# A change to a kernel

A Trainium2 kernel in Tile. Each change is traced through the code before it is run; then its result is given, and at the end why.

## The inputs

From the reference program:

~~~python
D_MODEL = 1024
BATCH = 1
SEQ = 512
DEPTH = 1
GLA_HEADS = 4
GLA_DK = 128
GLA_DV = 256
GLA_GATE_RANK = 16
GLA_TAU = 16.0
GLA_CHUNK = 64
NSA_HEADS = 8
NSA_GROUPS = 2
NSA_REP = NSA_HEADS // NSA_GROUPS
NSA_DH = 64
NSA_CMP_LEN = 32
NSA_CMP_STRIDE = 16
NSA_SLC_LEN = 64
NSA_N_SEL = 16
NSA_WINDOW = 512
NSA_Q_BLOCK = 128
D_FF = 2816
RMS_EPS = 1e-6
NEG = -1e30
GLA_QK_W = GLA_HEADS * GLA_DK
GLA_V_W = GLA_HEADS * GLA_DV
NSA_Q_W = NSA_HEADS * NSA_DH
NSA_KV_W = NSA_GROUPS * NSA_DH
NSA_GATE_W = NSA_HEADS * 3
IN_SPLITS = (GLA_QK_W, GLA_QK_W, GLA_V_W, GLA_V_W, GLA_GATE_RANK,
             NSA_Q_W, NSA_KV_W, NSA_KV_W, NSA_KV_W, NSA_KV_W, NSA_KV_W, NSA_KV_W,
             NSA_GATE_W, D_MODEL, D_MODEL)
IN_WIDTH = 4 * GLA_QK_W // 2 + 2 * GLA_V_W + GLA_GATE_RANK + NSA_Q_W + 6 * NSA_KV_W + NSA_GATE_W + 2 * D_MODEL
kernel_name = 'gla_nsa_hybrid_block'
_drawn_inputs = setup_inputs
def setup_inputs(seed: int = 0) -> dict:
    key = jax.random.key(seed)
    ks = jax.random.split(key, 24)
    f32 = jnp.float32
    def normal(k, shape, fan_in):
        return jax.random.normal(k, shape, f32) * (fan_in ** -0.5)
    def gain(k, shape):
        return 1.0 + 0.1 * jax.random.normal(k, shape, f32)
    Ld = DEPTH
    return {
        'x': jax.random.normal(ks[0], (BATCH, SEQ, D_MODEL), f32),
        'norm_mix_pre': gain(ks[1], (Ld, D_MODEL)),
        'norm_mix_post': gain(ks[2], (Ld, D_MODEL)),
        'norm_ffn_pre': gain(ks[3], (Ld, D_MODEL)),
        'norm_ffn_post': gain(ks[4], (Ld, D_MODEL)),
        'w_in': normal(ks[5], (Ld, D_MODEL, IN_WIDTH), D_MODEL),
        'gla_w_alpha2': normal(ks[6], (Ld, GLA_GATE_RANK, GLA_QK_W), GLA_GATE_RANK),
        'gla_b_alpha': 0.1 * jax.random.normal(ks[7], (Ld, GLA_QK_W), f32),
        'gla_norm_g': gain(ks[8], (Ld, GLA_DV)),
        'nsa_cmp_pe_k': 0.1 * jax.random.normal(ks[9], (Ld, NSA_CMP_LEN, NSA_DH), f32),
        'nsa_cmp_w1_k': normal(ks[10], (Ld, NSA_CMP_LEN * NSA_DH, NSA_DH), NSA_CMP_LEN * NSA_DH),
        'nsa_cmp_w2_k': normal(ks[11], (Ld, NSA_DH, NSA_DH), NSA_DH),
        'nsa_cmp_pe_v': 0.1 * jax.random.normal(ks[12], (Ld, NSA_CMP_LEN, NSA_DH), f32),
        'nsa_cmp_w1_v': normal(ks[13], (Ld, NSA_CMP_LEN * NSA_DH, NSA_DH), NSA_CMP_LEN * NSA_DH),
        'nsa_cmp_w2_v': normal(ks[14], (Ld, NSA_DH, NSA_DH), NSA_DH),
        'w_proj_gla': normal(ks[15], (Ld, GLA_V_W, D_MODEL), GLA_V_W),
        'w_proj_nsa': normal(ks[16], (Ld, NSA_Q_W, D_MODEL), NSA_Q_W),
        'w_out': normal(ks[17], (Ld, D_MODEL, D_MODEL), D_MODEL),
        'w_ffn_gate': normal(ks[18], (Ld, D_MODEL, D_FF), D_MODEL),
        'w_ffn_up': normal(ks[19], (Ld, D_MODEL, D_FF), D_MODEL),
        'w_ffn_down': normal(ks[20], (Ld, D_FF, D_MODEL), D_FF),
    }
def setup_inputs(seed=0):
    import zlib
    import numpy as np
    out = dict(_drawn_inputs(seed))
    spreads = {}
    factors = {'nsa_cmp_pe_k': 8.0}
    for name, (base, spread) in spreads.items():
        noise = np.random.default_rng([zlib.crc32(name.encode()), seed]).standard_normal(out[name].shape)
        drawn = base * np.exp(spread * noise) if base else spread * noise
        out[name] = jnp.asarray(drawn.astype(out[name].dtype))
    for name, factor in factors.items():
        out[name] = (out[name] * factor).astype(out[name].dtype)
    return out
~~~

## The kernel

This version passes the check below.

~~~python
from contextlib import ExitStack
import concourse.bass as bass
import concourse.tile as tile
from concourse import mybir
from concourse._compat import with_exitstack
from concourse.masks import make_identity
F32 = mybir.dt.float32
F32R = mybir.dt.float32r
U8 = mybir.dt.uint8
AF = mybir.ActivationFunctionType
OP = mybir.AluOpType
AX = mybir.AxisListType
PSUM = bass.MemoryType.PSUM
S = 512
D = 1024
KD = D // 128
NT = S // 128
EPS = 1e-6
HG = 4
HN = 8
DFF = 2816
KF = DFF // 128
NEG = -1e30
TOKW = 1320
TG = 440
QSCALE = 128.0 ** -0.5
NPRE = 6
T_GQ, T_GK, T_NQ, T_KV, T_R, T_MA, T_MB = 0, 4, 8, 12, 16, 24, 32
class Stream:
    def __init__(self, nc, pool, ahead):
        self.nc, self.pool, self.ahead = nc, pool, ahead
        self.src, self.done, self.pos, self.made = [], {}, 0, 0
    def plan(self, ap, cols):
        self.src.append((ap, cols))
    def _make(self, i):
        ap, cols = self.src[i]
        raw = self.pool.tile([128, 1024], F32, tag="wraw", bufs=3, name="wraw")
        self.nc.sync.dma_start(raw[:, :cols], ap)
        hi = self.pool.tile([128, 1024], F32R, tag="whi", bufs=2, name="whi")
        lo = self.pool.tile([128, 1024], F32R, tag="wlo", bufs=2, name="wlo")
        self.nc.scalar.copy(hi[:, :cols], raw[:, :cols])
        self.nc.vector.tensor_tensor(out=lo[:, :cols], in0=raw[:, :cols],
                                     in1=hi[:, :cols].bitcast(F32), op=OP.subtract)
        self.done[i] = (hi, lo)
    def next(self):
        upto = min(self.pos + 1 + self.ahead, len(self.src))
        while self.made < upto:
            self._make(self.made)
            self.made += 1
        r = self.done.pop(self.pos)
        self.pos += 1
        return r
def weave(main, side):
    n, m = len(main), len(side)
    j = 0
    for i, f in enumerate(main):
        f()
        while j < m and (j + 1) * n <= (i + 1) * m:
            side[j]()
            j += 1
    while j < m:
        side[j]()
        j += 1
@with_exitstack
def hybrid_block_kernel(ctx: ExitStack, tc: tile.TileContext, I, outT):
    nc = tc.nc
    act, dve, pool, pe = nc.scalar, nc.vector, nc.gpsimd, nc.tensor
    base = ctx.enter_context(tc.tile_pool(name="base", bufs=1))
    wts = ctx.enter_context(tc.tile_pool(name="wts", bufs=1))
    psum = ctx.enter_context(tc.tile_pool(name="psum", bufs=1, space=PSUM))
    def bank(tag):
        return psum.tile([128, 512], F32, tag=tag, bufs=2, name="ps_" + tag)
    ident = base.tile([128, 128], F32, name="ident")
    make_identity(nc, ident)
    ones = base.tile([128, 128], F32, name="ones")
    dve.memset(ones, 1.0)
    mhalf = base.tile([128, 16], F32, name="mhalf")
    dve.memset(mhalf, -0.5)
    eps4 = base.tile([128, 1], F32, name="eps4")
    dve.memset(eps4, 4.0 * EPS)
    def param(name, shape):
        t = base.tile(shape, F32, name="c_" + name)
        pool.dma_start(t, I[name])
        return t
    vecs = param("vecs", [128, 4 * KD + HG + 2])
    g_pre, g_post = vecs[:, 0:8], vecs[:, 8:16]
    g_fpre, g_fpost = vecs[:, 16:24], vecs[:, 24:32]
    b_alpha, g_gla = vecs[:, 32:36], vecs[:, 36:38]
    triu = param("triu", [128, 128])
    tril_neg = param("tril_neg", [128, 128])
    w_a2 = param("w_alpha2", [16, 512])
    hT = base.tile([128, KD, S], F32R, name="hT_hi")
    hTl = base.tile([128, KD, S], F32R, name="hT_lo")
    rb_x = base.tile([128, S], F32, name="rb_x")
    rs_x = base.tile([128, NT], F32, name="rs_x")
    st = Stream(nc, wts, 1)
    for g in range(3):
        for c in range(4):
            st.plan(I["w_tok"][g, :, c * 2 * TG:(c + 1) * 2 * TG], 2 * TG)
    order_t = ([T_GK + i for i in range(4)] + [T_GQ + i for i in range(4)]
               + [T_R + i for i in range(8)] + [T_NQ + i for i in range(4)] + [T_KV + 2, T_KV + 3]
               + [T_KV, T_KV + 1])
    for n in order_t:
        st.plan(I["w_t"][n], 1024)
    for n in range(NPRE):
        st.plan(I["w_t"][T_MA + n], 1024)
        st.plan(I["w_t"][T_MB + n], 1024)
    for n in range(8):
        if n >= NPRE:
            st.plan(I["w_t"][T_MA + n], 1024)
            st.plan(I["w_t"][T_MB + n], 1024)
        st.plan(I["w_proj"][n, :, 0:1024], 1024)
        st.plan(I["w_proj"][n, :, 1024:1536], 512)
    for n in range(8):
        st.plan(I["w_out"][n], 1024)
    for n in range(KF):
        st.plan(I["w_gate"][n], 1024)
        st.plan(I["w_up"][n], 1024)
    for n in range(8):
        for k0, kn in ((0, 8), (8, 8), (16, 6)):
            st.plan(I["w_down"][n, :, k0 * 128:(k0 + kn) * 128], kn * 128)
    def prod(ps, w, xh, xl, k0, kn, ktot):
        wh, wl = w
        for kk in range(kn):
            k = k0 + kk
            c = slice(kk * 128, (kk + 1) * 128)
            pe.matmul(ps, wh[:, c], xh(k), start=(k == 0), stop=False)
            pe.matmul(ps, wh[:, c], xl(k), start=False, stop=False)
            pe.matmul(ps, wl[:, c], xh(k), start=False, stop=(k == ktot - 1))
    def hh(k):
        return hT[:, k, :]
    def hl(k):
        return hTl[:, k, :]
    def dense_h(tag):
        ps = bank(tag)
        prod(ps, st.next(), hh, hl, 0, KD, KD)
        return ps
    def split(hi, lo, src):
        act.copy(hi, src)
        dve.tensor_tensor(out=lo, in0=src, in1=hi.bitcast(F32), op=OP.subtract)
    def token_sums(acc, tag):
        ps = bank(tag)
        for i in range(NT):
            for a in range(len(acc)):
                pe.matmul(ps[:, i:i + 1], acc[a][:, i * 128:(i + 1) * 128], ones[:, 0:1],
                          start=(a == 0), stop=(a == len(acc) - 1))
        return ps
    def rsqrt_mean(out, ps, n, eps):
        dve.tensor_scalar(out=out, in0=ps, scalar1=1.0 / n, scalar2=eps, op0=OP.mult, op1=OP.add)
        pool.tensor_tensor(out=out, in0=out, in1=mhalf[:, 0:NT], op=OP.pow)
    def over_partitions(rs, tag):
        ps = bank(tag)
        for i in range(NT):
            pe.matmul(ps[:, i * 128:(i + 1) * 128], rs[:, i:i + 1].to_broadcast([128, 128]), ident,
                      start=True, stop=True)
        return ps
    p_in = tc.tile_pool(name="xin", bufs=1)
    xin = p_in.__enter__()
    acc_x = xin.tile([128, S], F32, name="acc_x")
    for k in range(KD):
        xt = xin.tile([128, S], F32, tag="xt", bufs=4, name="xt")
        act.dma_start(xt, I["xT"][k])
        act.activation(out=hT[:, k, :], in_=xt, func=AF.Copy, scale=g_pre[:, k:k + 1])
        dve.scalar_tensor_tensor(out=hTl[:, k, :], in0=xt, scalar=g_pre[:, k:k + 1],
                                 in1=hT[:, k, :].bitcast(F32), op0=OP.mult, op1=OP.subtract)
        if k == 0:
            act.activation(out=acc_x, in_=xt, func=AF.Square)
        else:
            sq = xin.tile([128, S], F32, tag="sqx", bufs=2, name="sqx")
            act.activation(out=sq, in_=xt, func=AF.Square)
            pool.tensor_tensor(out=acc_x, in0=acc_x, in1=sq, op=OP.add)
    p_mid = tc.tile_pool(name="mid", bufs=1)
    p_tok = tc.tile_pool(name="tokv", bufs=1)
    tags = [("mm", "mm", "sc", "sc"), ("tp", "tp", "acc", "acc"), ("mm", "mm", "sc", "sc")]
    for g in range(3):
        pss = [bank(t) for t in tags[g]]
        for c in range(4):
            wh, wl = st.next()
            for i in range(NT):
                t = slice(i * 128, (i + 1) * 128)
                for kk in range(2):
                    k = 2 * c + kk
                    w = slice(kk * TG, (kk + 1) * TG)
                    o = pss[i][:, 0:TG]
                    pe.matmul(o, hT[:, k, t], wh[:, w], start=(k == 0), stop=False)
                    pe.matmul(o, hTl[:, k, t], wh[:, w], start=False, stop=False)
                    pe.matmul(o, hT[:, k, t], wl[:, w], start=False, stop=(k == KD - 1))
        if g == 0:
            ps = token_sums([acc_x], "acc")
            rsqrt_mean(rs_x, ps[:, 0:NT], D, EPS)
            ps = over_partitions(rs_x, "acc")
            act.copy(rb_x, ps)
            p_in.__exit__(None, None, None)
            mid = p_mid.__enter__()
            ah = mid.tile([128, 8, S], F32R, name="gla_hi")
            al = mid.tile([128, 8, S], F32R, name="gla_lo")
            tokb = mid.tile([128, NT, TOKW - 1024], F32, name="tokb")
            tokv = p_tok.__enter__()
            tok = [tokv.tile([128, 1024], F32, name="tok%d" % i) for i in range(NT)]
        for i in range(NT):
            c0, c1 = g * TG, (g + 1) * TG
            if c0 < 1024:
                act.activation(out=tok[i][:, c0:min(c1, 1024)], in_=pss[i][:, 0:min(c1, 1024) - c0], func=AF.Copy,
                               scale=rs_x[:, i:i + 1])
            if c1 > 1024:
                act.activation(out=tokb[:, i, 0:c1 - 1024], in_=pss[i][:, 1024 - c0:TG], func=AF.Copy,
                               scale=rs_x[:, i:i + 1])
    C_VS, C_VW, C_GATE, C_A = 0, 128, 256, 280
    qst = [mid.tile([128, S], F32, name="qst%d" % i) for i in range(4)]
    kst = {b: mid.tile([128, S], F32, name="kst" + b) for b in "sw"}
    gq = [base.tile([128, S], F32, tag="b%d" % h, name="gq%d" % h) for h in range(HG)]
    gk = [base.tile([128, S], F32, tag="b%d" % (4 + h), name="gk%d" % h) for h in range(HG)]
    def proj(dst, scale=None):
        ps = dense_h("mm")
        if scale is None:
            dve.tensor_tensor(out=dst, in0=ps, in1=rb_x, op=OP.mult)
        else:
            dve.scalar_tensor_tensor(out=dst, in0=ps, scalar=scale, in1=rb_x, op0=OP.mult, op1=OP.mult)
    p_gt = tc.tile_pool(name="glat", bufs=1)
    gt = p_gt.__enter__()
    triu8 = gt.tile([128, 128], U8, name="triu8")
    dve.tensor_copy(triu8, triu)
    keep = gt.tile([128, 8, 64], F32, name="keep")
    pool.memset(keep, 1.0)
    pool.memset(keep[:, :, 0:1], 0.0)
    ghalf = gt.tile([128, 2], F32, name="ghalf")
    dve.tensor_scalar(out=ghalf, in0=g_gla, scalar1=0.5, scalar2=None, op0=OP.mult)
    lam = gt.tile([128, HG, S], F32, name="lam")
    ats = []
    for i in range(2):
        t = gt.tile([128, NT, 128], F32, name="at%d" % i)
        pool.memset(t, 0.0)
        ats.append(t)
    aT = gt.tile([16, S], F32, tag="e1", bufs=1, name="aT")
    def gates_gla():
        ps = bank("tp")
        for i in range(NT):
            pe.transpose(ps[0:16, i * 128:(i + 1) * 128], tokb[:, i, C_A:C_A + 16], ident)
        dve.tensor_copy(aT, ps[0:16, :])
        for h in range(HG):
            low = gt.tile([128, S], F32, tag="e2" if h % 2 else "dd", bufs=1, name="low")
            ps = bank("sc")
            pe.matmul(ps, w_a2[:, h * 128:(h + 1) * 128], aT, start=True, stop=True)
            act.activation(out=lam[:, h], in_=ps, func=AF.Abs, bias=b_alpha[:, h:h + 1])
            dve.tensor_scalar(out=low, in0=ps, scalar1=b_alpha[:, h:h + 1], scalar2=0.0,
                              op0=OP.add, op1=OP.min)
            act.activation(out=lam[:, h], in_=lam[:, h], func=AF.Exp, scale=-1.0)
            act.activation(out=lam[:, h], in_=lam[:, h], func=AF.Ln, bias=1.0)
            pool.tensor_tensor(out=low, in0=low, in1=lam[:, h], op=OP.subtract)
            dve.tensor_tensor_scan(out=lam[:, h], data0=keep.rearrange("p c t -> p (c t)"), data1=low,
                                   initial=0.0, op0=OP.mult, op1=OP.add)
    gst = {}
    def gla_prep(h):
        bb = lam[:, h].rearrange("p (c t) -> p c t", t=64)
        last = bb[:, :, 63:64]
        T = 1.0 / 16.0
        e1 = gt.tile([128, S], F32, tag="e1", bufs=1, name="e1")
        e2 = gt.tile([128, S], F32, tag="e2", bufs=1, name="e2")
        dd = gt.tile([128, 8, 64], F32, tag="dd", bufs=1, name="dd")
        el = gt.tile([128, 8], F32, tag="el", bufs=2, name="el")
        dec = gt.tile([128, 4], F32, tag="dec", bufs=2, name="dec")
        dve.tensor_tensor(out=dd, in0=last.to_broadcast([128, 8, 64]), in1=bb, op=OP.subtract)
        act.activation(out=e1, in_=lam[:, h], func=AF.Exp, scale=T)
        act.activation(out=e2, in_=lam[:, h], func=AF.Exp, scale=-T)
        act.activation(out=dd, in_=dd, func=AF.Exp, scale=T)
        act.activation(out=el, in_=last.rearrange("p c o -> p (c o)"), func=AF.Exp, scale=T)
        el2 = el.rearrange("p (n two) -> p n two", two=2)
        dve.tensor_tensor(out=dec, in0=el2[:, :, 0], in1=el2[:, :, 1], op=OP.mult)
        def par(t, s):
            return t.rearrange("p (n two t) -> p n two t", two=2, t=64)[:, :, s, :]
        ddf = dd.rearrange("p c t -> p (c t)")
        q3 = gt.tile([128, NT, 3, 64], F32, tag="gq3", bufs=2, name="gq3")
        ke = gt.tile([128, NT, 64], F32, tag="gke", bufs=1, name="gke")
        kx = gt.tile([128, NT, 2, 64], F32, tag="gkx", bufs=1, name="gkx")
        ku = gt.tile([128, NT, 2, 64], F32, tag="gku", bufs=1, name="gku")
        for s in range(2):
            dve.scalar_tensor_tensor(out=q3[:, :, 2 * s, :], in0=par(gq[h], s), scalar=QSCALE, in1=par(e1, s),
                                     op0=OP.mult, op1=OP.mult)
        pool.tensor_tensor(out=q3[:, :, 1, :], in0=q3[:, :, 2, :],
                           in1=el2[:, :, 0:1].to_broadcast([128, NT, 64]), op=OP.mult)
        pool.tensor_tensor(out=ke, in0=par(gk[h], 0), in1=par(e2, 0), op=OP.mult)
        pool.tensor_tensor(out=kx[:, :, 1, :], in0=par(gk[h], 1), in1=par(e2, 1), op=OP.mult)
        pool.tensor_tensor(out=kx[:, :, 0, :], in0=par(gk[h], 0), in1=par(ddf, 0), op=OP.mult)
        pool.tensor_tensor(out=ku[:, :, 1, :], in0=par(gk[h], 1), in1=par(ddf, 1), op=OP.mult)
        pool.tensor_tensor(out=ku[:, :, 0, :], in0=kx[:, :, 0, :],
                           in1=el2[:, :, 1:2].to_broadcast([128, NT, 64]), op=OP.mult)
        gst[h] = [q3, ke, kx, ku, dec]
    def gla_attn(h):
        q3, ke, kx, ku, dec = gst[h]
        at = ats[h % 2]
        ps = bank("tp")
        for n in range(NT):
            pe.matmul(ps[0:64, n * 128:n * 128 + 64], ke[:, n, :], q3[:, n, 0, :], start=True, stop=True)
            pe.matmul(ps[:, n * 128 + 64:(n + 1) * 128], kx[:, n].rearrange("p s t -> p (s t)"), q3[:, n, 2, :],
                      start=True, stop=True)
        p4 = ps.rearrange("p (n c) -> p n c", c=128)
        for n in range(NT):
            dve.copy_predicated(out=at[0:64, n, 0:64], mask=triu8[0:64, 0:64], data=p4[0:64, n, 0:64])
            dve.copy_predicated(out=at[:, n, 64:128], mask=triu8[:, 64:128], data=p4[:, n, 64:128])
        ps = bank("tp")
        kut = gt.tile([128, 3, 128], F32, tag="gkut", bufs=1, name="gkut")
        for n in range(3):
            pe.transpose(ps[:, n * 128:(n + 1) * 128], ku[:, n].rearrange("p s t -> p (s t)"), ident)
        act.copy(kut.rearrange("p n d -> p (n d)"), ps[:, 0:384])
        gst[h].append(kut)
    def gla_state(h):
        q3, ke, kx, ku, dec, kut = gst[h]
        ss = gt.tile([128, 3, 256], F32, tag="gs", bufs=2, name="gs")
        for n in range(3):
            ps = bank("sc")
            pe.matmul(ps[:, 0:256], kut[:, n, :], tok[n][:, h * 256:(h + 1) * 256], start=True, stop=True)
            if n == 0:
                act.copy(ss[:, 0, :], ps[:, 0:256])
            else:
                dve.scalar_tensor_tensor(out=ss[:, n, :], in0=ss[:, n - 1, :], scalar=dec[:, n:n + 1],
                                         in1=ps[:, 0:256], op0=OP.mult, op1=OP.add)
        gst[h].append(ss)
    def gla_out(h):
        q3, ke, kx, ku, dec, kut, ss = gst[h]
        at = ats[h % 2]
        os = [bank("acc"), bank("acc")]
        for n in range(NT):
            c = slice(n * 128, (n + 1) * 128)
            for f in range(2):
                v = tok[n][:, h * 256 + f * 128:h * 256 + (f + 1) * 128]
                pe.matmul(os[f][:, c], v, at[:, n, :], start=True, stop=(n == 0))
                if n > 0:
                    pe.matmul(os[f][:, c], ss[:, n - 1, f * 128:(f + 1) * 128],
                              q3[:, n, 0:2, :].rearrange("p s t -> p (s t)"), start=False, stop=True)
        sq = []
        for f in range(2):
            t = gt.tile([128, S], F32, tag="gsq%d" % f, bufs=1, name="gsq")
            act.activation(out=t, in_=os[f], func=AF.Square)
            sq.append(t)
        pool.tensor_tensor(out=sq[0], in0=sq[0], in1=sq[1], op=OP.add)
        ps = token_sums(sq[0:1], "sc")
        rs = gt.tile([128, NT], F32, tag="grs", bufs=2, name="grs")
        rsqrt_mean(rs, ps[:, 0:NT], 256, EPS)
        rb = over_partitions(rs, "sc")
        for f in range(2):
            t = sq[f]
            sr = srs.pop((h, f))
            dve.scalar_tensor_tensor(out=t, in0=os[f], scalar=ghalf[:, f:f + 1], in1=sr, op0=OP.mult, op1=OP.mult)
            dve.tensor_tensor(out=t, in0=t, in1=rb, op=OP.mult)
            split(ah[:, 2 * h + f, :], al[:, 2 * h + f, :], t)
        del gst[h]
    srs = {}
    def proj_r(n):
        ps = dense_h("mm")
        t = gt.tile([128, S], F32, tag="sr", bufs=4, name="sr")
        th = gt.tile([128, S], F32, tag="th", bufs=1, name="th")
        dve.tensor_tensor(out=t, in0=ps, in1=rb_x, op=OP.mult)
        act.activation(out=th, in_=t, func=AF.Tanh, scale=0.5)
        dve.scalar_tensor_tensor(out=t, in0=th, scalar=1.0, in1=t, op0=OP.add, op1=OP.mult)
        srs[n // 2, n % 2] = t
    dense = ([lambda h=h: proj(gk[h]) for h in range(HG)] + [lambda h=h: proj(gq[h]) for h in range(HG)]
             + [lambda n=n: proj_r(n) for n in range(8)] + [lambda j=j: proj(qst[j], 0.125) for j in range(4)]
             + [lambda b=b: proj(kst[b]) for b in "sw"])
    steps = [lambda: gla_prep(0), lambda: gla_attn(0), lambda: gla_prep(1)]
    for h in range(HG):
        steps.append(lambda h=h: gla_state(h))
        if h + 1 < HG:
            steps.append(lambda h=h: gla_attn(h + 1))
        steps.append(lambda h=h: gla_out(h))
        if h + 2 < HG:
            steps.append(lambda h=h: gla_prep(h + 2))
    weave(dense[:8], [gates_gla])
    weave(dense[8:], steps)
    p_gt.__exit__(None, None, None)
    p_tok.__exit__(None, None, None)
    p_mid2 = tc.tile_pool(name="mid2", bufs=1)
    mid2 = p_mid2.__enter__()
    p_nsa = tc.tile_pool(name="nsa", bufs=1)
    nsa = p_nsa.__enter__()
    augq = nsa.tile([66, S], F32, name="augq")
    pool.dma_start(augq[64:66], I["aug"][:, 0, :])
    gates = nsa.tile([128, NT, 24], F32, name="gates")
    act.activation(out=gates, in_=tokb[:, :, C_GATE:C_GATE + 24], func=AF.Tanh, scale=0.5)
    dve.tensor_scalar(out=gates, in0=gates, scalar1=0.5, scalar2=0.5, op0=OP.mult, op1=OP.add)
    bh = [None] * 4
    bl = [None] * 4
    def gate_cols(branch):
        return gates.rearrange("p i (h b) -> p i h b", b=3)[:, :, :, branch]
    p_cmp = tc.tile_pool(name="cmp", bufs=1)
    p_att = tc.tile_pool(name="att", bufs=1)
    cmp = p_cmp.__enter__()
    augk = cmp.tile([66, S], F32, name="augk")
    pool.dma_start(augk[64:66], I["aug"][:, 1, :])
    cmp_bias = cmp.tile([128, NT, HN, 32], F32, name="cmp_bias")
    pool.dma_start(cmp_bias, I["cmp_bias"])
    cmp_mask = cmp.tile([128, NT, 32], F32, name="cmp_mask")
    pool.dma_start(cmp_mask, I["cmp_mask"])
    ct = {b: cmp.tile([128, 66 * 16], F32, name="ct" + b) for b in "kv"}
    cw1 = {b: cmp.tile([128, 16, 64], F32, name="cw1" + b) for b in "kv"}
    cw2 = {"k": cmp.tile([64, 128], F32, name="cw2k"), "v": cmp.tile([64, 64], F32, name="cw2v")}
    cpe = {b: cmp.tile([128, 16], F32, name="cpe" + b) for b in "kv"}
    for b in "kv":
        pool.dma_start(cw1[b], I["cmp_w1_" + b])
        pool.dma_start(cw2[b], I["cmp_w2_" + b])
        pool.dma_start(cpe[b], I["cmp_pe_" + b])
    for b in "kv":
        tmp = cmp.tile([128, S], F32, tag="ctmp", bufs=1, name="ctmp")
        proj(tmp)
        for g in range(2):
            r = slice(g * 64, (g + 1) * 64)
            pool.tensor_copy(ct[b][0:64, g * S:(g + 1) * S], tmp[r, :])
            act.copy(ct[b][64:128, g * S:(g + 1) * S - 1], tmp[r, 1:S])
        pool.tensor_copy(ct[b][:, 2 * S:2 * S + 32].rearrange("p (n two) -> p n two", two=2)[:, :, 0], cpe[b])
    kdg = cmp.tile([128, 2, 64], F32, name="kdg")
    pool.memset(kdg, 0.0)
    vc3 = [nsa.tile([96, 64], F32R, name="vc3_%d" % g) for g in range(2)]
    def compress(b):
        ps = bank("sc")
        blocks = ct[b].rearrange("p (n s) -> p n s", s=16)
        for p in range(16):
            o, w = p // 8, (2 * p) % 16
            pe.matmul(ps[0:64, 0:65], cw1[b][:, p, :], blocks[:, o:o + 65, w],
                      start=(p == 0), stop=(p == 15))
        bias = cmp.tile([64, 2], F32, name="cbias" + b)
        dve.tensor_copy(bias[:, 0:1], ps[0:64, 64:65])
        dve.tensor_scalar(out=bias[:, 1:2], in0=bias[:, 0:1], scalar1=0.5, scalar2=None, op0=OP.mult)
        th = cmp.tile([64, 64], F32, name="cth" + b)
        act.activation(out=th, in_=ps[0:64, 0:64], func=AF.Tanh, scale=0.5, bias=bias[:, 1:2])
        z = cmp.tile([64, 64], F32, name="cz" + b)
        dve.tensor_scalar(out=z, in0=ps[0:64, 0:64], scalar1=bias[:, 0:1], scalar2=None, op0=OP.add)
        hid = cmp.tile([64, 2, 32], F32, name="chid" + b)
        dve.scalar_tensor_tensor(out=hid.rearrange("p g n -> p (g n)"), in0=th, scalar=1.0, in1=z,
                                 op0=OP.add, op1=OP.mult)
        dve.memset(hid[:, :, 31:32], 0.0)
        return hid
    def compress_k():
        hid = compress("k")
        ps = bank("sc")
        pe.matmul(ps[:, 0:64], cw2["k"], hid.rearrange("p g n -> p (g n)"), start=True, stop=True)
        for g in range(2):
            for r in range(2):
                act.activation(out=kdg[r * 64:(r + 1) * 64, g, r * 32:(r + 1) * 32],
                               in_=ps[r * 64:(r + 1) * 64, g * 32:(g + 1) * 32], func=AF.Copy, scale=0.5)
    def compress_v():
        hid = compress("v")
        dup = cmp.tile([64, 2, 3, 32], F32, name="cdup")
        ps = bank("sc")
        for g in range(2):
            for r in range(3):
                pool.tensor_copy(dup[:, g, r, :], hid[:, g, :])
            pe.matmul(ps[0:96, g * 64:(g + 1) * 64], dup[:, g].rearrange("p r n -> p (r n)"), cw2["v"],
                      start=True, stop=True)
        vs = cmp.tile([96, 2, 64], F32, name="cvs")
        act.activation(out=vs.rearrange("p g d -> p (g d)"), in_=ps[0:96, 0:128], func=AF.Copy, scale=0.5)
        vt = cmp.tile([96, 2, 64], F32R, name="cvt")
        dve.tensor_copy(vt, vs)
        for g in range(2):
            dve.tensor_copy(vc3[g][0:64, :], vs[0:64, g, :])
            dve.tensor_tensor(out=vc3[g][64:96, :], in0=vs[64:96, g, :], in1=vt[64:96, g, :].bitcast(F32),
                              op=OP.subtract)
    pc = [nsa.tile([128, S], F32, name="pc%d" % g) for g in range(2)]
    pcs = cmp.tile([128, NT, HN, 32], F32, name="pcs")
    cz = cmp.tile([128, NT, HN], F32, name="cZ")
    cm = cmp.tile([128, NT, HN], F32, name="cM")
    def cmp_scores():
        for half in range(2):
            ps = bank("sc")
            for ii in range(2):
                i = 2 * half + ii
                for j in range(4):
                    pe.matmul(ps[:, ii * 256 + j * 64:ii * 256 + (j + 1) * 64], qst[j][:, i * 128:(i + 1) * 128],
                              kdg[:, j // 2, :], start=True, stop=True)
            dve.tensor_tensor(out=pcs[:, 2 * half:2 * half + 2].rearrange("p i h n -> p (i h n)"), in0=ps,
                              in1=cmp_bias[:, 2 * half:2 * half + 2].rearrange("p i h n -> p (i h n)"), op=OP.add)
    def cmp_softmax():
        f = pcs.rearrange("p i h n -> p (i h) n")
        m = cm.rearrange("p i h -> p (i h)")
        z = cz.rearrange("p i h -> p (i h)")
        dve.tensor_reduce(out=m, in_=f, axis=AX.X, op=OP.max)
        dve.tensor_tensor(out=f, in0=f, in1=m.unsqueeze(2).to_broadcast([128, 32, 32]), op=OP.subtract)
        act.activation(out=f, in_=f, func=AF.Exp)
        for i in range(NT):
            dve.tensor_tensor(out=pcs[:, i], in0=pcs[:, i],
                              in1=cmp_mask[:, i:i + 1, :].to_broadcast([128, HN, 32]), op=OP.mult)
        dve.tensor_reduce(out=z, in_=f, axis=AX.X, op=OP.add)
        dve.tensor_scalar(out=z, in0=z, scalar1=1e-20, scalar2=None, op0=OP.max)
        dve.reciprocal(z, z)
        dve.tensor_tensor(out=cz, in0=cz, in1=gate_cols(0), op=OP.mult)
        dve.tensor_tensor(out=f, in0=f, in1=z.unsqueeze(2).to_broadcast([128, 32, 32]), op=OP.mult)
    def cmp_transpose():
        for g in range(2):
            ps = bank("tp")
            for i in range(NT):
                pe.transpose(ps[:, i * 128:(i + 1) * 128],
                             pcs[:, i, 4 * g:4 * g + 4, :].rearrange("p h n -> p (h n)"), ident)
            act.copy(pc[g], ps)
    ka, kb, vh, vl = {}, {}, {}, {}
    for b in "sw":
        kb[b] = nsa.tile([128, S], F32R, name="kb" + b)
        ka[b] = nsa.tile([128, S], F32R, name="ka" + b)
        vh[b] = nsa.tile([128, NT, 64], F32R, name="vh" + b)
        vl[b] = nsa.tile([128, NT, 64], F32R, name="vl" + b)
        pool.tensor_copy(kb[b][64:66, :], augk[64:66, :])
    def group_setup(g):
        a, o = slice(g * 64, g * 64 + 64), slice((1 - g) * 64, (1 - g) * 64 + 64)
        for b in "sw":
            act.copy(ka[b][a, :], kst[b][a, :])
            pool.tensor_copy(ka[b][o, :], kst[b][a, :])
            dve.tensor_tensor(out=kb[b][0:64, :], in0=kst[b][a, :], in1=ka[b][a, :].bitcast(F32), op=OP.subtract)
            c = (C_VS if b == "s" else C_VW) + g * 64
            v = tokb[:, :, c:c + 64]
            dve.tensor_copy(vh[b], v)
            dve.tensor_tensor(out=vl[b], in0=v, in1=vh[b].bitcast(F32), op=OP.subtract)
    heads = {}
    def head_setup(h):
        e = h % 2
        q = qst[h // 2]
        a, o = slice(e * 64, e * 64 + 64), slice((1 - e) * 64, (1 - e) * 64 + 64)
        q1 = att.tile([128, S], F32R, tag="q1", bufs=2, name="q1")
        q3 = att.tile([66, S], F32R, tag="q3", bufs=2, name="q3")
        act.copy(q1[a, :], q[a, :])
        dve.tensor_tensor(out=q1[o, :], in0=q[a, :], in1=q1[a, :].bitcast(F32), op=OP.subtract)
        pool.tensor_copy(q3[0:64, :], q[a, :])
        pool.tensor_scalar(out=q3[64:66, :], in0=augq[64:66, :], scalar1=2.0 ** -(h + 1), scalar2=None,
                           op0=OP.mult)
        heads[h] = (q1, q3)
    OFF = [0, 128, 384, 768]
    units = {}
    def scores(h, b):
        q1, q3 = heads[h]
        p = att.tile([128, 1280], F32, tag="p", bufs=2, name="p")
        mx = att.tile([128, NT], F32, tag="mx", bufs=2, name="mx")
        z = att.tile([128, NT], F32, tag="z", bufs=2, name="z")
        for blks in ((0, 2), (1,), (3,)):
            ps = bank("sc")
            col = 0
            for i in blks:
                n = 128 * (i + 1)
                s = ps[:, col:col + n]
                t = slice(i * 128, (i + 1) * 128)
                pe.matmul(s, q1[:, t], ka[b][:, 0:n], start=True, stop=False)
                pe.matmul(s, q3[0:66, t], kb[b][0:66, 0:n], start=False, stop=True)
                col += n
            col = 0
            for i in blks:
                n = 128 * (i + 1)
                s = ps[:, col:col + n]
                d = s[:, n - 128:n]
                dve.tensor_tensor(out=d, in0=d, in1=tril_neg, op=OP.add)
                dve.tensor_reduce(out=mx[:, i:i + 1], in_=s, axis=AX.X, op=OP.max, negate=True)
                act.activation(out=p[:, OFF[i]:OFF[i] + n], in_=s, func=AF.Exp, bias=mx[:, i:i + 1],
                               accum_out=z[:, i:i + 1])
                col += n
        dve.reciprocal(z, z)
        dve.tensor_tensor(out=z, in0=z, in1=gates[:, :, 3 * h + (1 if b == "s" else 2)], op=OP.mult)
        for i in range(NT):
            n = 128 * (i + 1)
            o = p[:, OFF[i]:OFF[i] + n]
            pool.tensor_scalar(out=o, in0=o, scalar1=z[:, i:i + 1], scalar2=None, op0=OP.mult)
        units[h, b] = p
    accs = {}
    def head_start(h):
        g, r = h // 4, slice((h % 4) * 32, (h % 4) * 32 + 32)
        c3 = att.tile([96, S], F32R, tag="c3", bufs=1, name="c3")
        pool.tensor_copy(c3[0:32, :], pc[g][r, :])
        act.copy(c3[64:96, :], pc[g][r, :])
        ch = att.tile([128, S], F32R, tag="ch", bufs=1, name="ch")
        act.copy(ch[r, :], pc[g][r, :])
        dve.tensor_tensor(out=c3[32:64, :], in0=pc[g][r, :], in1=ch[r, :].bitcast(F32), op=OP.subtract)
        ps = bank("acc")
        accs[h] = ps
        pe.matmul(ps[0:64, :], vc3[g], c3, start=True, stop=False)
    def values(h, b):
        p = units.pop((h, b))
        ps = accs[h]
        parts = {}
        def turn(k):
            tp = bank("tp")
            for i in range(k, NT):
                pe.transpose(tp[:, i * 128:(i + 1) * 128],
                             p[:, OFF[i] + k * 128:OFF[i] + (k + 1) * 128], ident)
            r = slice(k * 128, S)
            ph = att.tile([128, S], F32R, tag="ph", bufs=2, name="ph")
            pl = att.tile([128, S], F32R, tag="pl", bufs=2, name="pl")
            split(ph[:, r], pl[:, r], tp[:, r])
            parts[k] = (ph, pl)
        def add(k):
            ph, pl = parts.pop(k)
            r = slice(k * 128, S)
            pe.matmul(ps[0:64, r], vh[b][:, k, :], ph[:, r], start=False, stop=False)
            pe.matmul(ps[0:64, r], vh[b][:, k, :], pl[:, r], start=False, stop=False)
            pe.matmul(ps[0:64, r], vl[b][:, k, :], ph[:, r], start=False, stop=(b == "w" and k == NT - 1))
        turn(0)
        for k in range(NT):
            if k + 1 < NT:
                turn(k + 1)
            add(k)
    def head_end(h):
        j, e = h // 2, slice((h % 2) * 64, (h % 2) * 64 + 64)
        ps = accs.pop(h)
        if h % 2 == 0:
            bh[j] = mid2.tile([128, S], F32R, name="bh%d" % j)
            bl[j] = mid2.tile([128, S], F32R, name="bl%d" % j)
            act.copy(bh[j][e, :], ps[0:64, :])
            dve.tensor_tensor(out=bl[j][e, :], in0=ps[0:64, :], in1=bh[j][e, :].bitcast(F32), op=OP.subtract)
        else:
            t = att.tile([128, S], F32, tag="ch", bufs=1, name="bo")
            act.copy(t[e, :], ps[0:64, :])
            act.copy(bh[j][e, :], ps[0:64, :])
            dve.tensor_tensor(out=bl[j][e, :], in0=t[e, :], in1=bh[j][e, :].bitcast(F32), op=OP.subtract)
    order_u = [(h, b) for h in range(HN) for b in "sw"]
    steps = []
    prev = None
    def after(u):
        h, b = u
        values(h, b)
        if b == "w":
            head_end(h)
    for u in order_u:
        h, b = u
        def first(h=h, b=b):
            if b == "s":
                if h % 4 == 0:
                    group_setup(h // 4)
                head_setup(h)
            scores(h, b)
        if h == 4 and b == "s":
            steps.append(lambda u=prev: after(u))
            prev = None
        steps.append(first)
        if b == "s":
            steps.append(lambda h=h: head_start(h))
        if prev is not None:
            steps.append(lambda u=prev: after(u))
        prev = u
    steps.append(lambda: after(prev))
    mths = {}
    def merge_gate(n, x, t):
        ps = dense_h("mm")
        dve.tensor_tensor(out=t, in0=ps, in1=rb_x, op=OP.mult)
        act.activation(out=t, in_=t, func=AF.Tanh, scale=0.5)
        mths[n, x] = t
    def pre_gate(i):
        if i < 8:
            t = base.tile([128, S], F32, tag="b%d" % i, name="mth%d" % i)
        else:
            t = mid2.tile([128, S], F32, name="mth%d" % i)
        merge_gate(i // 2, i % 2, t)
    dense = [lambda i=i: pre_gate(i) for i in range(2 * NPRE)]
    weave(dense[:4], [compress_k, compress_v, cmp_scores, cmp_softmax, cmp_transpose])
    p_cmp.__exit__(None, None, None)
    att = p_att.__enter__()
    weave(dense[4:], steps)
    p_att.__exit__(None, None, None)
    p_nsa.__exit__(None, None, None)
    p_mix = tc.tile_pool(name="mixp", bufs=1)
    mixp = p_mix.__enter__()
    mh = mixp.tile([128, 8, S], F32R, name="mix_hi")
    ml = mixp.tile([128, 8, S], F32R, name="mix_lo")
    for n in range(8):
        ths = []
        for x in range(2):
            if n >= NPRE:
                merge_gate(n, x, mixp.tile([128, S], F32, tag="mth%d" % x, bufs=2, name="mth"))
            ths.append(mths.pop((n, x)))
        pa = bank("sc")
        prod(pa, st.next(), lambda k: ah[:, k, :], lambda k: al[:, k, :], 0, 8, 8)
        pb = bank("sc")
        prod(pb, st.next(), lambda k: bh[k], lambda k: bl[k], 0, 4, 4)
        for x, ps in ((0, pa), (1, pb)):
            dve.scalar_tensor_tensor(out=ths[x], in0=ths[x], scalar=1.0, in1=ps, op0=OP.add, op1=OP.mult)
        dve.tensor_tensor(out=ths[0], in0=ths[0], in1=ths[1], op=OP.add)
        split(mh[:, n, :], ml[:, n, :], ths[0])
    p_out = tc.tile_pool(name="outp", bufs=1)
    outp = p_out.__enter__()
    x1 = [base.tile([128, S], F32, tag="b%d" % k, name="x1_%d" % k) for k in range(8)]
    def norm_in(ps, k, ysk, acc, p):
        act.copy(ysk, ps)
        if k == 0:
            act.activation(out=acc, in_=ps, func=AF.Square)
        else:
            sq = p.tile([128, S], F32, tag="nsq", bufs=2, name="nsq")
            act.activation(out=sq, in_=ps, func=AF.Square)
            pool.tensor_tensor(out=acc, in0=acc, in1=sq, op=OP.add)
    acc1 = outp.tile([128, S], F32, name="acc1")
    for n in range(8):
        ps = bank("mm")
        prod(ps, st.next(), lambda k: mh[:, k, :], lambda k: ml[:, k, :], 0, 8, 8)
        norm_in(ps, n, x1[n], acc1, outp)
    rs1 = base.tile([128, NT], F32, name="rs1")
    ps = token_sums([acc1], "tp")
    rsqrt_mean(rs1, ps[:, 0:NT], D, 4.0 * EPS)
    rb1 = over_partitions(rs1, "tp")
    acc2 = outp.tile([128, S], F32, name="acc2")
    for k in range(KD):
        xt = outp.tile([128, S], F32, tag="xt2", bufs=2, name="xt2")
        nc.sync.dma_start(xt, I["xT"][k])
        y = x1[k]
        dve.scalar_tensor_tensor(out=y, in0=y, scalar=g_post[:, k:k + 1], in1=rb1, op0=OP.mult, op1=OP.mult)
        dve.tensor_tensor(out=x1[k], in0=y, in1=xt, op=OP.add)
        act.activation(out=hT[:, k, :], in_=x1[k], func=AF.Copy, scale=g_fpre[:, k:k + 1])
        dve.scalar_tensor_tensor(out=hTl[:, k, :], in0=x1[k], scalar=g_fpre[:, k:k + 1],
                                 in1=hT[:, k, :].bitcast(F32), op0=OP.mult, op1=OP.subtract)
        if k == 0:
            act.activation(out=acc2, in_=x1[k], func=AF.Square)
        else:
            sq = outp.tile([128, S], F32, tag="nsq", bufs=2, name="nsq2")
            act.activation(out=sq, in_=x1[k], func=AF.Square)
            pool.tensor_tensor(out=acc2, in0=acc2, in1=sq, op=OP.add)
    def norm2():
        rs2 = base.tile([128, NT], F32, name="rs2")
        ps = token_sums([acc2], "tp")
        rsqrt_mean(rs2, ps[:, 0:NT], D, EPS)
        ps = over_partitions(rs2, "tp")
        act.copy(rb_x, ps)
    first = (dense_h("mm"), dense_h("mm"))
    norm2()
    p_out.__exit__(None, None, None)
    p_mix.__exit__(None, None, None)
    p_mid2.__exit__(None, None, None)
    p_mid.__exit__(None, None, None)
    p_ffn = tc.tile_pool(name="ffn", bufs=1)
    ffn = p_ffn.__enter__()
    fh = ffn.tile([128, KF, S], F32R, name="f_hi")
    fl = ffn.tile([128, KF, S], F32R, name="f_lo")
    for n in range(KF):
        pg, pu = first if n == 0 else (dense_h("mm"), dense_h("sc"))
        a = ffn.tile([128, S], F32, tag="fa", bufs=2, name="fa")
        u = ffn.tile([128, S], F32, tag="fu", bufs=2, name="fu")
        dve.tensor_tensor(out=a, in0=pg, in1=rb_x, op=OP.mult)
        act.activation(out=a, in_=a, func=AF.Silu)
        dve.tensor_tensor(out=u, in0=pu, in1=rb_x, op=OP.mult)
        dve.tensor_tensor(out=a, in0=a, in1=u, op=OP.mult)
        split(fh[:, n, :], fl[:, n, :], a)
    y2 = [ffn.tile([128, S], F32, name="y2_%d" % k) for k in range(8)]
    acc3 = ffn.tile([128, S], F32, name="acc3")
    for n in range(8):
        ps = bank("mm" if n % 2 == 0 else "sc")
        for k0, kn in ((0, 8), (8, 8), (16, 6)):
            prod(ps, st.next(), lambda k: fh[:, k, :], lambda k: fl[:, k, :], k0, kn, KF)
        norm_in(ps, n, y2[n], acc3, ffn)
    rs3 = ffn.tile([128, NT], F32, name="rs3")
    ps = token_sums([acc3], "tp")
    rsqrt_mean(rs3, ps[:, 0:NT], D, EPS)
    rb3 = over_partitions(rs3, "tp")
    for k in range(KD):
        dve.scalar_tensor_tensor(out=y2[k], in0=y2[k], scalar=g_fpost[:, k:k + 1], in1=rb3, op0=OP.mult, op1=OP.mult)
        pool.tensor_tensor(out=y2[k], in0=y2[k], in1=x1[k], op=OP.add)
        (nc.sync if k % 2 == 0 else nc.scalar).dma_start(outT[k], y2[k])
    p_ffn.__exit__(None, None, None)
def _arrays(inputs):
    import numpy as np
    a = {k: np.asarray(v) for k, v in inputs.items()}
    c = np.ascontiguousarray
    f4 = np.float32
    def tiles(w):
        k, n = w.shape
        return c(w.reshape(k // 128, 128, n // 128, 128).transpose(2, 1, 0, 3).reshape(n // 128, 128, k))
    def col(v):
        return v.reshape(-1, 128).T
    w = a["w_in"][0]
    cut = np.cumsum([0, 512, 512, 1024, 1024, 16, 512, 128, 128, 128, 128, 128, 128, 24, 1024, 1024])
    names = ["gq", "gk", "gv", "gr", "ga", "nq", "kc", "vc", "ks", "vs", "kw", "vw", "gate", "mA", "mB"]
    p = {n: w[:, cut[i]:cut[i + 1]] for i, n in enumerate(names)}
    w_tok = np.concatenate([p[n] for n in ("gv", "vs", "vw", "gate", "ga")], axis=1)
    w_tok = c(w_tok.reshape(KD, 128, 3, TG).transpose(2, 1, 0, 3).reshape(3, 128, KD * TG))
    w_t = tiles(np.concatenate([p[n] for n in ("gq", "gk", "nq", "kc", "vc", "ks", "kw", "gr", "mA", "mB")], axis=1))
    out = {
        "xT": c(a["x"][0].T.reshape(KD, 128, S)),
        "vecs": c(np.concatenate([col(a["norm_mix_pre"][0]), col(a["norm_mix_post"][0]), col(a["norm_ffn_pre"][0]),
                                  col(a["norm_ffn_post"][0]), col(a["gla_b_alpha"][0]), col(a["gla_norm_g"][0])],
                                 axis=1)),
        "w_alpha2": c(a["gla_w_alpha2"][0]),
        "w_tok": w_tok,
        "w_t": w_t,
        "w_proj": tiles(np.concatenate([a["w_proj_gla"][0], a["w_proj_nsa"][0]], axis=0)),
        "w_out": tiles(a["w_out"][0]),
        "w_gate": tiles(a["w_ffn_gate"][0]),
        "w_up": tiles(a["w_ffn_up"][0]),
        "w_down": tiles(a["w_ffn_down"][0]),
    }
    for b in "kv":
        out["cmp_w1_" + b] = c(a["nsa_cmp_w1_" + b][0].reshape(16, 128, 64).transpose(1, 0, 2))
        out["cmp_pe_" + b] = c(a["nsa_cmp_pe_" + b][0].reshape(16, 128).T)
    out["cmp_w2_k"] = c(np.concatenate([a["nsa_cmp_w2_k"][0]] * 2, axis=1))
    out["cmp_w2_v"] = c(a["nsa_cmp_w2_v"][0])
    i = np.arange(128)
    out["triu"] = (i[:, None] <= i[None, :]).astype(f4)
    out["tril_neg"] = np.where(i[None, :] <= i[:, None], 0.0, NEG).astype(f4)
    t = np.arange(S)
    aug = np.zeros((2, 2, S), f4)
    aug[0, 0], aug[1, 0] = -t, 1.0
    aug[0, 1], aug[1, 1] = 1.0, t
    out["aug"] = aug
    end = 16 * np.arange(32) + 31
    ok = (end[None, :] <= t[:, None]) & (np.arange(32) < 31)[None, :]
    slope = 2.0 ** -(np.arange(HN) + 1.0)
    bias = np.where(ok[:, None, :], -slope[None, :, None] * (t[:, None] - end[None, :])[:, None, :], NEG)
    out["cmp_bias"] = c(bias.reshape(NT, 128, HN, 32).transpose(1, 0, 2, 3).astype(f4))
    out["cmp_mask"] = c(ok.reshape(NT, 128, 32).transpose(1, 0, 2).astype(f4))
    return out
def kernel(**inputs):
    import numpy as _np
    import concourse.bacc as _bacc
    import concourse.tile as _tile
    from concourse import mybir as _mybir
    from concourse.bass_utils import run_bass_kernel_spmd as _run
    arrays = {"in_" + n: v for n, v in _arrays(inputs).items()}
    nc = _bacc.Bacc("TRN2", target_bir_lowering=False, num_devices=1)
    I = {n[3:]: nc.dram_tensor(n, v.shape, _mybir.dt.from_np(v.dtype), kind="ExternalInput").ap()
         for n, v in arrays.items()}
    out = nc.dram_tensor("out_t", (KD, 128, S), F32, kind="ExternalOutput").ap()
    with _tile.TileContext(nc) as tc:
        hybrid_block_kernel(tc, I, out)
    r = _run(nc, [arrays], core_ids=[0])
    o = _np.asarray(r.results[0]["out_t"]).reshape(D, S)
    return _np.ascontiguousarray(o.T).reshape(1, S, D)
~~~

## The check

Each version is built for the chip and then run in the instruction-level simulator with its race detector on. The run must end, and the outputs must be finite and agree with the reference within bounds. A version can fail by a data race, a semaphore race, a deadlock, NaN or inf, wrong values, a read of memory that it has not written, or a refusal by the build. The simulator fills memory that was never written with NaN and refuses most reads of bytes that still belong to an earlier tile. Tile gives a tile its slot at its first write; tiles of one tag take their slots in the order in which the code first writes them, while other ready work may be reordered; a deadlock over slots is found when the kernel is built. The race detector takes semaphore waits and drains, with what follows from them, as order. Queue order serves between TensorE's matmuls and transposes, except in the row-tile case below; on another engine it does not order a compute instruction's write after an earlier compute instruction's read, whatever the distance. It also counts as data races, when nothing orders them, two engines on one PSUM bank and 32-partition quadrant, reads included; two matmuls from different row tiles of one tiling mode into one bank and quadrant; and two Pool instructions in which different Q7 cores both read or both write the same 16 partitions, the cores being counted from each operand's start partition. A wait on an engine's compute instruction covers its earlier compute instructions. Most reads of SBUF or PSUM bytes last written under another tensor's name are refused, padding included.

## Change 1, to the kernel above

~~~diff
--- before.py
+++ after.py
@@ -64,6 +64,7 @@
 @with_exitstack
 def hybrid_block_kernel(ctx: ExitStack, tc: tile.TileContext, I, outT):
     nc = tc.nc
+    ctx.enter_context(tc.manual_schedule())
     act, dve, pool, pe = nc.scalar, nc.vector, nc.gpsimd, nc.tensor
     base = ctx.enter_context(tc.tile_pool(name="base", bufs=1))
     wts = ctx.enter_context(tc.tile_pool(name="wts", bufs=1))
~~~

### Trace

1. The diff has one hunk. After `nc = tc.nc` it adds `ctx.enter_context(tc.manual_schedule())`, which stays open for the whole kernel body. No operand, shape, tag, bank or index changes. What changes is who picks the instruction order: the printed lines leave out the body of `manual_schedule`. Its name says that instructions keep the order in which the code writes them. This rests on the name alone.

2. The consequence to test follows. With the default scheduler, a first write whose tag has no free slot can wait while other ready work is placed ahead of it. In code order, every tile's slot must already have been given up by instructions written earlier. So for each tag: does a new tile's first write come before the last read of the tile whose slot it needs?

3. Weight stream: `wraw` has 3 slots, `whi` and `wlo` 2 each, `ahead` is 1. The call of `next()` for position i makes tile i+1, which takes the slot of i-1. The matmuls of i-1 were written right after its own `next()`, before this call. First trip: makes 0 and 1. Position 12, the first `w_t` tile: makes 13 over 11, whose matmuls ended the g=2 loop. Code order serves here.

4. PSUM in the token loop: g=0 holds mm, mm, sc, sc, and `token_sums` and `over_partitions` take the two acc banks. g=1 takes tp, tp, acc, acc after `act.copy(rb_x, ps)` is written. g=2 retakes mm and sc after the g=0 evacuations. Each bank's readers precede its reuse.

5. `gates_gla`: `weave(dense[:8], [gates_gla])` has n=8, m=1, so the side step runs after i=7. `low` alternates dd, e2, dd, e2, and each is last read by its own scan before its tag returns. `aT` in e1 is last read by the h=3 matmul, before `gla_prep(0)` writes e1. Nothing blocks.

6. The second weave: main is `dense[8:]`, 8 + 4 + 2 = 14 entries. Side `steps` is prep0, attn0, prep1, then state0, attn1, out0, prep2, state1, attn2, out1, prep3, state2, attn3, out2, state3, out3: 16 entries. The condition is `(j + 1) * 14 <= (i + 1) * 16`.
 i=0: 14<=16, prep0. i=1: 28<=32, attn0. i=2: 42<=48, prep1. i=3: 56<=64, state0. i=4: 70<=80, attn1. i=5: 84<=96, out0. i=6: 98 and 112<=112, prep2 and state1.

7. Tag `sr`: `t = gt.tile([128, S], F32, tag="sr", bufs=4, name="sr")`. Main i=0..3 are `proj_r(0)` to `proj_r(3)`, filling all four slots. Main i=4 is `proj_r(4)`, whose first write is `dve.tensor_tensor(out=t, in0=ps, in1=rb_x, op=OP.mult)`; it needs the slot of sr 0. Who reads sr 0 last? `sr = srs.pop((h, f))` and the DVE `scalar_tensor_tensor` in `gla_out(0)`, written only after main i=5. The fifth sr write therefore comes two main steps' worth of code before its slot can be released.

8. Can another engine break this? Both the waiting write and the releasing read are VectorE instructions, and that queue is strict FIFO in the Trainium skill's SBUF/PSUM and engine descriptions (PSUM Partial Sum Buffer). The write waits for a read queued behind it. `gla_out(0)` also needs the DVE predicated copies of attn0, which are earlier, so the default scheduler can run it ahead of `proj_r(4)`'s write: that explains the pass before the change. In code order the cycle closes on itself, on every timing.

9. Remaining tags in brief. `gq3` has 2 slots, and prep2 follows out0. `gkut` has 1, and attn1 follows state0. In the NSA part `p` has 2 slots, and `after(prev)` is written within the next unit before a third `p`. `ch` is read inside its own step. The acc banks hold head h and h-1 at most, with `head_end(h-1)` before `head_start(h+1)`. The b0..b7 tags pass from gq/gk to `mth` to `x1` after their last reads. None adds a second cycle.

10. Weighing: no operand changes, so values and legality are unaffected. The single certain fault, given code order, is the fifth `sr` tile wanting a slot whose reader comes later on the same queue. It would be met when slots are assigned at build, before any simulation. The forecast is a deadlock; the doubt is whether the context still lets Tile move work past a blocked write.

Verdict before the run: it deadlocks (chance of passing: 6 in 100).

### Result

The version deadlocked.

~~~text
DeadlockException: Deadlock detected!
Tile wraw_1385 (needed by I-1386, InstDMACopy from kernel.py::38) is waiting for a slot of tag 'wraw' (without tag= or offset=, a tile's tag is its name) of pool 'wts' (bufs=3); all of that tag's slots are held by wraw_1179, wraw_1257, wraw_1326.
Tile sr_1150 (needed by I-1152, InstTensorTensor from kernel.py::353) is waiting for a slot of tag 'sr' (without tag= or offset=, a tile's tag is its name) of pool 'glat' (bufs=4); all of that tag's slots are held by sr_1045, sr_1104, sr_927, sr_986.
If the tiles on a line above must be live at the same time, raise bufs= for their tag or give some of them another tag.
  line 809, in kernel: with _tile.TileContext(nc) as tc:
~~~

## Trying a fix

Step 7 found it: `sr_1150`, needed by I-1152, is the fifth `sr`; the four holders are `proj_r(0)` to `proj_r(3)`. The `wraw_1385` line likely only follows from the stalled VectorE. Six slots cover the peak: six before `gla_out(0)`, four kept plus two before `gla_out(1)`.

~~~diff
--- before.py
+++ after.py
@@ -349,5 +349,5 @@
     def proj_r(n):
         ps = dense_h("mm")
-        t = gt.tile([128, S], F32, tag="sr", bufs=4, name="sr")
+        t = gt.tile([128, S], F32, tag="sr", bufs=6, name="sr")
         th = gt.tile([128, S], F32, tag="th", bufs=1, name="th")
         dve.tensor_tensor(out=t, in0=ps, in1=rb_x, op=OP.mult)
~~~

With `bufs=6`, `proj_r(5)` fills the last slot, `gla_out(0)` frees two, and `proj_r(6)` and `proj_r(7)` take them. Two more 2 KiB tiles raise the open SBUF pools from about 200 to 204 KiB per partition, under the usable 208. The other rotating tags, recounted in code order, show each last read written before the reuse. The doubt is a fault hidden behind this one, or the unprinted behaviour of `manual_schedule`. Chance of passing: 88 in 100.

The patched version passed the check.

The patched version passed in the simulator and was not run on a chip. With two more `sr` slots and `manual_schedule()` still in force, the whole order builds, and the `wraw` wait is gone with its `bufs=3` untouched, as the try thought likely. The patch cures the fault for the check. It gives up 4 KiB per partition while pool `glat` is open and adds no order. The code shows no other tag to mend.

## Why change 1 failed

The rule: where an engine keeps its written order, a tile's slot cannot be released by an instruction that stands behind the write waiting for it on the same engine. It follows from the in-order queue and from Tile's giving a slot at the first write. Before the change the same four `sr` slots served, because the default scheduler may place the ready `gla_out(0)` work before the blocked write.

On a chip. The build stops while the instructions are being ordered, so no program exists and nothing reaches a chip.

The trace in hindsight. The forecast was right, by the right cause. Steps 6 to 8 decided it, and recounted they hold. The patched version, which changes only the `sr` count, agrees with step 9 that no other tag blocks.

Step 3 is false where it says that tile i+1 "takes the slot of i-1": this holds for `whi` and `wlo` with 2 slots, but `wraw` has 3, so tile i+1 takes the slot of i-2, and tile 13 that of 10.

Steps 1, 2 and 10 rested on the name of `manual_schedule`. The result settles the doubt for VectorE: Tile did not move the freeing reads past the blocked write. Step 2 is too strict where it says that every slot must be given up by instructions written earlier: the `wraw` tiles that held slots appear to be written after the blocked `sr` write, so work of another queue did go past it. Step 8's account of the earlier pass relied on the default scheduler reordering.

To carry over. When a change fixes a Tile kernel to its written order, take each tag with N slots and go through its first writes from the (N+1)th on in the woven order. For each, check that the last access to one of the tiles holding those slots is written before it. If each of these tiles has its last access later on the same in-order engine, the build deadlocks. If one has it later on another engine, the slot can still be freed, unless that access or another access to the tile is queued behind the blocked write or waits, directly or through other work, for the blocked write or for something queued behind it.
